# A change to a kernel

A Trainium2 kernel in raw Bass. Each change is traced through the code before it is run; then its result is given, and at the end why.

## The inputs

From the reference program:

~~~python
D_MODEL = 1024
BATCH = 1
SEQ = 512
DEPTH = 1
EPS = 1e-6
NEG = -1e30
A_HEADS = 8
A_KV_HEADS = 2
A_HEAD_DIM = 64
WINDOW = 128
BLOCK = 128
N_BUCKETS = 32
MAX_DISTANCE = 128
B_HEADS = 8
Q_LORA = 384
KV_LORA = 256
NOPE_DIM = 64
ROPE_DIM = 32
V_DIM = 64
ROPE_THETA = 10000.0
A_WIDTH = A_HEADS * A_HEAD_DIM
B_WIDTH = B_HEADS * V_DIM
MIX_WIDTH = A_WIDTH + B_WIDTH
IN_SPLITS = (A_WIDTH, A_KV_HEADS * A_HEAD_DIM, A_KV_HEADS * A_HEAD_DIM, Q_LORA, KV_LORA, ROPE_DIM)
IN_WIDTH = sum(IN_SPLITS)
N_EXPERTS = 16
EXPERT_FF = 1024
CAPACITY_FACTOR = 2
GRID_W = 64
CTX_LEN = 256
N_MIXERS = 2
A_HEADS_2 = 4
A_DK = 128
A_DV = 256
N_DIR = 2
CHUNK = 64
D_FF = 2816
A_PROJ = 2 * A_HEADS_2 * A_DK + A_HEADS_2 * A_DV + D_MODEL + 2 * N_DIR * A_HEADS_2
N_A = sum(1 for i in range(DEPTH) if i % N_MIXERS == 0)
N_B = DEPTH - N_A
_drawn_inputs = setup_inputs
def setup_inputs(seed=0):
    out = dict(first_inputs(seed))
    for name, value in second_inputs(seed + 1).items():
        if name != "x":
            out[name + "_2"] = value
    return out
def setup_inputs(seed=0):
    import zlib
    import numpy as np
    out = dict(_drawn_inputs(seed))
    spreads = {}
    factors = {'a_sink': 8.0,
     'b_mod_2': 3.183,
     'g_mix_2': 3.853,
     'g_ffn_2': 5.35,
     'a_head_gain_2': 8.0,
     'f_b_conv_2': 8.0}
    for name, (base, spread) in spreads.items():
        noise = np.random.default_rng([zlib.crc32(name.encode()), seed]).standard_normal(out[name].shape)
        drawn = base * np.exp(spread * noise) if base else spread * noise
        out[name] = __import__('jax').numpy.asarray(drawn.astype(out[name].dtype))
    for name, factor in factors.items():
        out[name] = (out[name] * factor).astype(out[name].dtype)
    return out
~~~

## The kernel

This version passes the check below. Parts that the changes do not touch are left out, as marked.

~~~python
from contextlib import ExitStack
import math
import numpy as np
import concourse.bass as bass
from concourse import mybir
F32 = mybir.dt.float32
F32R = mybir.dt.float32r
ALU = mybir.AluOpType
ACT = mybir.ActivationFunctionType
AX = mybir.AxisListType
P = 128
S = 512
D = 1024
NT = S // P
KD = D // P
HALF = 512
# ... lines 17 to 21 left out
ZCH = 480
# ... lines 23 to 27 left out
CTXN = 256
NCT = CTXN // P
# ... lines 30 to 33 left out
SLOT = 2048
RINGN = 16
NCHUNK = 24 * PAIRS
RING = 0
W_IN, W_QB, W_KVB, W_O = 0, 11520, 13824, 16384
XR = 24576
PERS = 28672
T16 = 33280
Z = 37376
QKV = 43136
SPARE = 51328
WORDS = 53190
SHARED = {
    "pe_front": "pe_ln1 pe_vec pe_bvec pe_vec2 pe_xT pe_z pe_T",
    "pe_window": "pe_As pe_At pe_Ao pe_mod",
    "pe_latent": "pe_qb pe_kv pe_mc pe_bT pe_Bs pe_Bt pe_Bo pe_on",
    "pe_route": "pe_wo pe_h2T pe_lg pe_affT pe_posT",
# ... lines 51 to 54 left out
    "pe_mlstm": "pe_kr pe_rg pe_mb pe_Ms pe_St pe_Mo pe_yT pe_w2",
    "pe_ffn": "pe_hF pe_up pe_dn",
# ... lines 57 to 63 stand in the diff
    "act_ffn": "cv1 cs gh whi hh fin_a",
    "pool_mlstm": "vone kp dmm qs yo",
    "pool_ffn": "hl gl_lo",
    "dve_stats": "rs1e rs1 stA stA_e stA_r stC_e stC_r st2r st2e st2i rO1 rO3 rs2e rs2 rs3e rs3 rsAe rsA rsMe rsM rs4e rs4 rs5h rs5e rs5",
# ... lines 68 to 74 stand in the diff
    "act_ctx": "ssqc rscs xc hcT vc",
    "pe_ctx": "pe_hcT pe_vc",
# ... lines 77 to 90 left out
    def inc(self, name, key=0, by=1):
        shared = SEM_OF.get(name, name)
        self.count[shared] = self.count.get(shared, 0) + by
        self.here[name, key] = self.count[shared]
        return self.sem(name), by
    def at(self, name, key=0):
        return self.sem(name), self.value(name, key)
# ... lines 98 to 123 left out
def program(nc, I, out, known):
# ... lines 125 to 129 left out
    with ctx:
        M = Marks(nc, ctx, known)
        inc, at = M.inc, M.at
        base = -(-nc.sbuf_base // 32) * 32
        SB = ctx.enter_context(nc.sbuf_tensor("sb", [P, WORDS], F32))
        def place(name, off, n, dtype):
            return nc.alloc_sbuf_tensor_at(name, [P, n], dtype, offset=base + 4 * off)
        R_LOW = place("r_low", 0, 12288, F32R)
        R_MID = place("r_mid", 12288, 12288, F32R)
        R_TOP = place("r_top", T16, 9728, F32R)
# ... lines 140 to 144 left out
        def sb(off, *shape):
            n = int(np.prod(shape))
            v = SB[:, off:off + n]
            if len(shape) == 2:
                return v.rearrange("p (a b) -> p a b", a=shape[0])
            if len(shape) == 3:
                return v.rearrange("p (a b c) -> p a b c", a=shape[0], b=shape[1])
            return v
        def view(v, *shape):
            return v.rearrange("p (a b) -> p a b", a=shape[0])
        def bank(b, n=HALF):
            return PS[:, b * HALF:b * HALF + n]
# ... lines 157 to 170 left out
        ssq, rs = small(16), small(16)
        st = small(NT, 13)
        st2 = small(3, NT, 8)
        mxA, negA, sumA, esA = small(32), small(32), small(32), small(32)
        negB, sumB = small(32), small(32)
        mc = small(2, 48)
# ... lines 177 to 195 left out
        R_MOD = place("r_mod", MODROW, 3 * HALF, F32R)
        assert where[0] <= T16, where[0] - T16
        hot, outside, bvec = modrow[:, 0, :], modrow[:, 1, :], modrow[:, 2, :]
        w_in, w_in_lo, w_in_hi = (view(v[:, 0:KD * 1440], KD) for v in (RAW, R_LOW, R_MID))
        w_qb = sb(W_QB, 3, 768)
        w_kvb = sb(W_KVB, 2, 1024)
        w_o = sb(W_O, KD, D)
        w_mod = [sb(o, 3072) for o in (0, 3072, 6144, W_O, W_O + 3072)]
        x_res = sb(XR, NT, D)
        xT_hi = [place(f"r_xhi{k}", T16 + k * S, S, F32R) for k in range(KD)]
        xT_lo = [place(f"r_xlo{k}", QKV + k * S, S, F32R) for k in range(KD)]
        junk = sb(QKV + 7168, D)
        zsq = sb(XR, NT, QKW)
        zqk = sb(Z, NT, QKW)
        zr = sb(Z + NT * QKW, NT, ZR)
        cqT = sb(Z, 5, S)
        qTa = sb(QKV, 4, S)
        kz = sb(QKV + 2048, 2, S)
        bias = sb(QKV + 4096, AH, 384)
# ... lines 215 to 220 stand in the diff
        pB = [sb(o, S) for o in (SPARE, SPARE + S, SPARE + 2 * S, Z + 4096)]
        pT = [[sb(XR + 2048 * g + 1024 * e, NT, 256) for e in range(2)] for g in range(2)]
        sqB = [sb(XR + 2560, 1280), sb(XR + 1024, 1280)]
        rope_t = sb(XR, 4 * 128)
        qkT_hi, qkT_lo = ([[place(f"r_{part}{j}{h}", o + 1024 * n + 512 * j, S, F32R)[0:BW, :] for j in range(2)]
                           for h, o in enumerate((Z, Z + 2048, RING + 6 * SLOT, RING + 7 * SLOT))] for n, part in enumerate(("bh", "bl")))
# ... lines 227 to 229 left out
        rO = mxA[:, 0:8]
        h2 = sb(Z, NT, D)
        h2T = sb(QKV + 4096, 2, KD, P)
        g2row = sb(QKV + 6144, D)
        junk2 = sb(SPARE + 512, D)
# ... lines 235 to 237 left out
        SLOT_AT = [RING + SLOT * n for n in range(12)] + [T16, T16 + SLOT]
# ... lines 239 to 246 left out
        yehi = place("r_yehi", YEHI, D, F32R)
        yelo = place("r_yelo", YE, D, F32R)
        ye = sb(YE, D)
        xe = place("x_rows", YEHI, D, F32)
        actT = [sb(Z + 4096, 4, P), sb(Z + 5120, 4, P)]
        GT = place("r_gt", SPARE, S, F32R)
        sil = act = sb(SPARE + 512, S)
        onehot = view(place("r_onehot", SPARE + 1024, NT * P, F32R)[:, :], NT)
# ... lines 255 to 258 left out
        kr = sb(MODROW, MH, NT, MDK)
        krc = sb(SPARE, NCT, MH * MDK)
# ... lines 261 to 267 stand in the diff
        Mn_lo = place("r_mnl", QKV + 6656, S, F32R)[0:36, :]
        ident_r = place("r_id", QKV + 7680, 40, F32R)[0:36, :]
        refs = sb(QKV + 7936, 7, 36)[0:36, :, :]
        gates = sb(Z, 5, ALLN)
        osig = sb(Z, NT, D)
        xs = sb(T16, NT, D)
        ym = sb(T16, NT, D)
        decay = [sb(QKV + 4096, 2, S), sb(QKV, 2, S)]
        qs = [sb(QKV + 5120, 2, S), sb(QKV + 1024, 2, S)]
        kp = [sb(o, 2 * 5, MDK).rearrange("p (d t) c -> p d t c", d=2) for o in (Z + 4096, QKV + 2048)]
        def state_at(h, d, i):
            n = 4 * d + i
            if n == 7:
                return sb(SPARE + 1024 + MDX * (h % 2), MDX)
# ... lines 282 to 352 left out
        bank_of = {}
        EXPERT_ORDER = [("g", 0), ("u", 0), ("g", 1), ("u", 1), ("y", 0), ("y", 1)]
        @block.tensor
        def _(pe):
            owner = {}
            turn = [0]
            def claim(b, *freed_by):
                for m in owner.get(b, ()):
                    pe.wait_ge(*at(*m))
                owner[b] = freed_by
                return b
# ... lines 364 to 368 left out
            def split_product(o, a_hi, a_lo, b_hi, b_lo, first, last):
                pe.matmul(o, a_hi, b_hi, start=first, stop=False)
                pe.matmul(o, a_hi, b_lo, start=False, stop=False)
                return pe.matmul(o, a_lo, b_hi, start=False, stop=last)
# ... lines 373 to 394 left out
            for half in range(2):
# ... lines 396 to 398 left out
                for k in range(KD):
# ... lines 400 to 412 left out
                    for i in range(6):
# ... lines 414 to 416 left out
                        tok, col = slice(t * P, (t + 1) * P), slice(c * ZCH, (c + 1) * ZCH)
# ... lines 418 to 520 left out
            def first_heads():
# ... lines 522 to 524 left out
                for t in range(NT):
                    if t == NT - 1:
                        mod_half(14)
                    pe.wait_ge(*at("qk", t))
# ... lines 529 to 534 left out
            def b_scores(u):
                h, n = b_unit(u)
                if u % 2 == 0:
                    pe.wait_ge(*at("ql_b", h))
                    pe.wait_ge(*at("kl_b", h))
# ... lines 540 to 542 left out
                split_product(bank(x), q_hi[:, c], q_lo[:, c], k_hi, k_lo, True, True).then_inc(*inc("pe_Bs", u))
            def b_values(g):
                x = fixed(7, ("Bo", g), ("oTb", g))
                for kk in range(NT):
                    for e in range(2):
                        if kk == 0:
                            pe.wait_ge(*at("ptB", 4 * g + 2 * e + 1))
# ... lines 550 to 553 left out
            def out_squares(i):
                x = fixed(7 if i else 4, ("on", i), ("rO1", i))
                pe.wait_ge(*(at("sumG", 7) if i else at("sumA", 3)))
                for t in range(NT):
                    mm = pe.matmul(bank(x)[:, t:t + 1], sumO[:, i, t * P:(t + 1) * P], ones[:, 0:1], start=True, stop=True)
                mm.then_inc(*inc("pe_on", i))
            pe.wait_ge(*at("kr_ready"))
# ... lines 561 to 565 left out
            for u in range(32):
                if u < 29:
                    b_scores(u + 3)
                x = fixed(3 + u % 2, ("Bt", u), ("ptB", u))
                pe.wait_ge(*at("Bp", u))
# ... lines 571 to 578 left out
                    b_values(u // 4 - 1)
            b_values(7)
# ... lines 581 to 589 stand in the diff
                    pe.wait_ge(*at("xc", tt))
                for k in range(KD):
                    if k % 2 == 0:
                        x = nb(("hcT", k // 2), ("hcT", k + 1), banks=7)
                    for tt in range(NCT):
# ... lines 595 to 598 left out
            def turn_affinities():
                x2 = nb("affT", ("affT", 0), banks=7)
                pe.wait_ge(*at("aff"))
# ... lines 602 to 611 stand in the diff
                        mm = pe.matmul(bank(bank_of["vc", tt]), hcT[:, k, tt * P:(tt + 1) * P], w_vc[:, k, :],
                                       start=(k == 0), stop=(k == KD - 1))
                        if k == KD // 2 - 1 and tt == NCT - 1:
# ... lines 615 to 621 stand in the diff
                    x = nb(("h2T", t, kh), ("h2T_" + "da"[kh], t), banks=7)
                    pe.wait_ge(*at("h2", (t, kh)))
                    for k in range(4):
                        tr = pe.transpose(bank(x)[:, k * P:(k + 1) * P], h2[:, t, (4 * kh + k) * P:(4 * kh + k + 1) * P], ident)
                    tr.then_inc(*inc("pe_h2T", (t, kh)))
            def logits(t):
                pe.wait_ge(*at("h2T_d", t))
                pe.wait_ge(*at("h2T_a", t))
                for k in range(KD):
                    mm = pe.matmul(PS[:, 7 * HALF + 16 * t:7 * HALF + 16 * (t + 1)], h2T[:, t % 2, k, :], wr[:, k, :],
# ... lines 632 to 655 stand in the diff
            for t in range(NT):
                tr = pe.transpose(bank(x)[:, t * 16:(t + 1) * 16], posr.bitcast(F32)[:, t * P:(t + 1) * P], ident[0:16, 0:16])
            tr.then_inc(*inc("pe_posT"))
            def gather(i):
                pe.wait_ge(*at("x_onehot", i))
                for hf in range(2):
                    claim(6 + hf, ("x_xe_" + "da"[hf], i))
                    for t in range(NT):
# ... lines 664 to 666 left out
                        for part in (h2hi, h2lo):
                            mm = pe.matmul(bank(6 + hf), onehot[:, t, :], part[t][:, hf * HALF:(hf + 1) * HALF],
                                           start=(t == 0 and part is h2hi), stop=(t == NT - 1 and part is h2lo))
# ... lines 670 to 1043 left out
        def _(eng):
            act_ = nc.scalar.activation
            def copy(o, i_, scale=1.0, bias=0.0):
                return act_(o, i_, ACT.Identity, bias=bias, scale=scale)
# ... lines 1048 to 1097 left out
            for t in range(NT):
# ... lines 1099 to 1101 left out
                copy(zr[:, t, 0:2 * ZCH - QKW], b[:, QKW - ZCH:ZCH], scale=rs[:, t:t + 1]).then_inc(*inc("z_a", (t, 1)))
# ... lines 1103 to 1130 left out
            def a_exp(b, parts):
                for i in parts:
# ... lines 1133 to 1136 left out
                    act_(t_, t_, ACT.Exp, bias=negA[:, x:x + 1], accum_out=sumA[:, x:x + 1]).then_inc(*inc("Ae", (b, i)))
# ... lines 1138 to 1147 left out
            for b in range(8):
# ... lines 1149 to 1158 left out
                if g == 0 and n >= 2:
                    eng.wait_ge(*at("sumA", n - 2))
# ... lines 1161 to 1166 left out
            eng.wait_ge(*at("krr"))
            eng.wait_ge(*at("As", (7, 3)))
            copy(kb.rearrange("p t (h w) -> p t h w", w=BW)[:, :, :, NOPE:BW],
                 zr[:, :, 768:800].unsqueeze(2).broadcast_to([P, NT, BH, ROPE])).then_inc(*inc("kr_ready"))
            for t in range(NT):
                s_ = sqB[t % 2]
                eng.wait_ge(*at("pe_qb", (t, 0)))
                copy(qb[:, t, 0:384], bank(bank_of["qb", t, 0], 384)).then_inc(*inc("qb_a", t))
                eng.wait_ge(*at("qb_d", t))
                eng.wait_ge(*at("qb_a", t))
# ... lines 1177 to 1182 left out
                copy(vb[:, t, 0:256].rearrange("p (h w) -> p h w", w=VD), src[:, :, NOPE:P]).then_inc(*inc("kv_a", t))
                eng.wait_ge(*at("kv_d", t))
                eng.wait_ge(*at("kv_a", t))
# ... lines 1186 to 1189 left out
            def b_q(h):
                if h >= 4:
                    eng.wait_ge(*at("pe_Bs", 8 * (h // 2 - 2) + 7))
                for j, (name, col) in enumerate((("qh", qcolB[0:BW, :]), ("kh", col2[0:BW, C_BKN:C_BKN + 1]))):
                    eng.wait_ge(*at("pe_bT", (h, j)))
                    x = bank_of["bT", h, j]
                    copy(qkT_hi[h % 4][j], PS[0:BW, x * HALF:(x + 1) * HALF], scale=col).then_inc(*inc(name, h))
            def b_exp(u):
                if u >= 4:
                    eng.wait_ge(*at("pe_Bt", u - 4))
                eng.wait_ge(*at("negB", u))
                act_(pB[u % 4], bank(bank_of["Bs", u]), ACT.Exp, bias=negB[:, u:u + 1],
                     accum_out=sumB[:, u:u + 1]).then_inc(*inc("Be", u))
            def b_out(g):
                eng.wait_ge(*at("pe_Bo", g))
                if g >= 4:
                    eng.wait_ge(*at("sumG", g - 2))
                act_(sqG[:, g % 2, :] if g >= 2 else sumO[:, 1, 256 * g:256 * g + 256], bank(bank_of["Bo", g], 256),
# ... lines 1208 to 1213 stand in the diff
                eng.wait_ge(*at("pe_mod", 15))
                copy(modrow[:, r, :], bank(5 + r)).then_inc(*inc("modrow", r))
            b_exp(0)
            b_exp(1)
            for u in range(32):
# ... lines 1219 to 1224 left out
                copy(pT[g % 2][j // 2][:, :, j % 2 * P:(j % 2 + 1) * P],
                     bank(bank_of["Bt", u]).rearrange("p (k q) -> p k q", k=NT)).then_inc(*inc("ptB", u))
                if u % 8 in (1, 4) and u < 24:
# ... lines 1228 to 1234 stand in the diff
                eng.wait_ge(*at("pe_h2T", (t, 1)))
                if t >= 2:
                    eng.wait_ge(*at("pe_lg", t - 2))
                copy(h2T[:, t % 2, 4:8, :], bank(bank_of["h2T", t, 1]).rearrange("p (k q) -> p k q", k=4)).then_inc(*inc("h2T_a", t))
                copy(h2hi[t][:, :], h2[:, t, :]).then_inc(*inc("h2hi", t))
            for t in range(NT):
                if t == NT - 1:
                    for k in range(KD):
                        eng.wait_ge(*at("pe_hcT", k // 2))
# ... lines 1244 to 1251 stand in the diff
                for hf in range(2):
                    eng.wait_ge(*at("x1", (t, 1, hf)))
                    act_(junk2[:, hf * HALF:(hf + 1) * HALF], x_res[:, t, hf * HALF:(hf + 1) * HALF], ACT.Square,
# ... lines 1255 to 1260 stand in the diff
                        if tt:
                            eng.wait_ge(*at("ssqc", tt - 1))
                        act_(sb(SLOT_AT[7], D), xc[tt], ACT.Square, accum_out=ssq[:, 12 + tt:13 + tt]).then_inc(*inc("ssqc", tt))
                if t == 1:
                    eng.wait_ge(*at("rsc"))
                    for tt in range(NCT):
                        copy(xc[tt], xc[tt], scale=rs[:, 12 + tt:13 + tt]).then_inc(*inc("xc", tt))
            h2_evac(3)
            eng.wait_ge(*at("lgm"))
# ... lines 1270 to 1272 left out
            for tt in range(NCT):
                eng.wait_ge(*at("pe_vc", tt))
# ... lines 1275 to 1316 left out
            for t in range(NT):
# ... lines 1318 to 1320 left out
                act_(sb(T16, D), x_res[:, t, :], ACT.Square, accum_out=ssq[:, 8 + t:9 + t]).then_inc(*inc("ssq3", t))
                if t == 1:
                    eng.wait_ge(*at("rs3", 0))
                    copy(xn[:, 0, :], x_res[:, 0, :], scale=rs[:, 8:9]).then_inc(*inc("xn_a", 0))
                eng.wait_ge(*at("rs3e", t))
                act_(rs[:, 8 + t:9 + t], rs[:, 8 + t:9 + t], ACT.Sqrt).then_inc(*inc("rs3s", t))
            eng.wait_ge(*at("rs3", NT - 1))
            copy(xn[:, NT - 1, HALF:D], x_res[:, NT - 1, HALF:D], scale=rs[:, 11:12]).then_inc(*inc("xn_a", NT - 1))
            def h_cols(k):
                eng.wait_ge(*at("pe_hT", k))
                act_(hT_x[k], bank(bank_of["hT", k]), ACT.Identity, scale=gs1[:, k:k + 1], bias=mc[:, 0, k:k + 1]).then_inc(*inc("hT_a", k))
# ... lines 1332 to 1541 left out
        def _(eng):
            ve = nc.vector
            def mean_eps(o, i_, n):
                return ve.tensor_scalar(o, i_, 1.0 / n, EPS, ALU.mult, ALU.add)
# ... lines 1546 to 1608 left out
            ve.tensor_tensor(kr, kr, st[:, :, 12:13].broadcast_to([P, NT, ROPE]), ALU.mult).then_inc(*inc("kr0"))
# ... lines 1610 to 1615 left out
            def a_soft1(b):
# ... lines 1617 to 1631 left out
                ve.tensor_tensor(esA[:, x], sink[:, 4 * g:4 * g + 4], negA[:, x], ALU.add).then_inc(*inc("esA0", b))
            def sum_a(n):
                eng.wait_ge(*at("sqA", 2 * n + 1))
                ve.tensor_reduce(sumO[:, 0, n * P:(n + 1) * P], sqA[:, n % 2, :, :].rearrange("p k q -> p q k"), AX.X,
                                 ALU.add).then_inc(*inc("sumA", n))
            eng.wait_ge(*at("bias_in"))
            a_soft1(0)
            for b in range(8):
# ... lines 1640 to 1644 left out
                ve.tensor_tensor(esA[:, x], esA[:, x], sumA[:, x], ALU.add).then_inc(*inc("Aden", b))
                eng.wait_ge(*at("Aden", b))
                ve.reciprocal(esA[:, x], esA[:, x]).then_inc(*inc("Arec", b))
# ... lines 1648 to 1660 left out
            eng.wait_ge(*at("kr0"))
            rotate(ve, rope_t, kr[:, :, 0:16], kr[:, :, 16:32], [tabk[:, j, :, :] for j in range(4)], (NT, 16), "krr", 0).then_inc(*inc("krr"))
            sum_a(3)
            def l_queries(t):
                eng.wait_ge(*at("pe_qb", (t, 1)))
                ve.tensor_copy(qb[:, t, 384:768], bank(bank_of["qb", t, 1], 384)).then_inc(*inc("qb_d", t))
# ... lines 1667 to 1671 left out
            def l_keys(t):
# ... lines 1673 to 1675 left out
                ve.tensor_copy(vb[:, t, 256:512].rearrange("p (h w) -> p h w", w=VD), src[:, :, NOPE:P]).then_inc(*inc("kv_d", t))
            def l_key_sums(t):
                eng.wait_ge(*at("sqBk", t))
                ve.tensor_reduce(st2[:, 1, t, :], sqB[t % 2][:, 768:1280].rearrange("p (h w) -> p h w", w=NOPE), AX.X,
                                 ALU.add).then_inc(*inc("st2r", t))
                eng.wait_ge(*at("st2r", t))
                mean_eps(st2[:, 0:2, t, :], st2[:, 0:2, t, :], NOPE)
                mean_eps(st2[:, 2, t, :], st2[:, 2, t, :], ROPE).then_inc(*inc("st2e", t))
            def l_norm(t):
                eng.wait_ge(*at("st2s", t))
                ve.reciprocal(st2[:, :, t, :], st2[:, :, t, :]).then_inc(*inc("st2i", t))
# ... lines 1687 to 1690 left out
                a.then_inc(*inc("qkn", t))
            def l_rotate(t):
                q3 = qb[:, t, :].rearrange("p (h w) -> p h w", w=BW)
                eng.wait_ge(*at("qkn", t))
                rotate(ve, rope_t, q3[:, :, NOPE:NOPE + 16], q3[:, :, NOPE + 16:BW],
                       [tabq[:, j, t, :].unsqueeze(1).broadcast_to([P, BH, 16]) for j in range(4)], (BH, 16), "qrr", t).then_inc(*inc("qk", t))
# ... lines 1697 to 1707 left out
            def mod_cols():
                for r in range(3):
                    eng.wait_ge(*at("pe_mc", r))
                    src = bank(bank_of["mc", r]).rearrange("p (q j w) -> p j q w", q=4, j=4)
                    for v in range(2):
                        a = ve.tensor_tensor(mc[:, v, 16 * r:16 * r + 16].rearrange("p (j q) -> p j q", j=4), src[:, :, :, v],
                                             col1[:, C_BMOD + 16 * r:C_BMOD + 16 * r + 16].rearrange("p (j q) -> p j q", j=4), ALU.add)
                    a.then_inc(*inc("mc", r))
                eng.wait_ge(*at("mc", 2))
                for o, sc, g in ((gs1, mc[:, 0, 8:16], C_GMIX), (gsc, mc[:, 1, 8:16], C_GMIX), (gs2, mc[:, 0, 32:40], C_GFFN)):
                    a = ve.scalar_tensor_tensor(o, sc, 1.0, col1[:, g:g + 8], ALU.add, ALU.mult)
                a.then_inc(*inc("gcols"))
            def b_rest(h):
                for j, (name, col) in enumerate((("q", qcolB[0:BW, :]), ("k", col2[0:BW, C_BKN:C_BKN + 1]))):
                    eng.wait_ge(*at(name + "h", h))
                    x = bank_of["bT", h, j]
                    ve.scalar_tensor_tensor(qkT_lo[h % 4][j], PS[0:BW, x * HALF:(x + 1) * HALF], col,
                                            qkT_hi[h % 4][j].bitcast(F32), ALU.mult, ALU.subtract).then_inc(*inc(name + "l_b", h))
# ... lines 1726 to 1731 stand in the diff
                if g >= 4:
                    eng.wait_ge(*at("sumG", g - 2))
                ve.tensor_tensor(o, o, sqG[:, g % 2, :], ALU.add).then_inc(*inc("sumG", g))
# ... lines 1735 to 1737 left out
            mean_eps(rO[:, 0:4], bank(bank_of["on", 0], 4), HALF).then_inc(*inc("rO1", 0))
            def b_normalise(u):
                eng.wait_ge(*at("Be", u))
                ve.reciprocal(sumB[:, u:u + 1], sumB[:, u:u + 1]).then_inc(*inc("Brec", u))
                eng.wait_ge(*at("Brec", u))
                ve.tensor_scalar(pB[u % 4], pB[u % 4], sumB[:, u:u + 1], None, ALU.mult).then_inc(*inc("Bp", u))
# ... lines 1744 to 1746 left out
            for u in range(32):
# ... lines 1748 to 1752 left out
                    b_rest(u // 8 * 2 + u % 8 // 5 + 2)
                if u >= 16 and u % 4 == 0:
# ... lines 1755 to 1762 stand in the diff
            ve.reciprocal(rO, rO).then_inc(*inc("rO3"))
            eng.wait_ge(*at("rO3"))
            eng.wait_ge(*at("x_again"))
            eng.wait_ge(*at("g2_in"))
            def h2_evac(t):
                eng.wait_ge(*at("pe_h2T", (t, 0)))
                if t >= 2:
                    eng.wait_ge(*at("pe_lg", t - 2))
                ve.tensor_copy(h2T[:, t % 2, 0:4, :], bank(bank_of["h2T", t, 0]).rearrange("p (k q) -> p k q", k=4)).then_inc(*inc("h2T_d", t))
            def h2_rest(t):
# ... lines 1773 to 1800 stand in the diff
                eng.wait_ge(*at("rs2s", t))
                ve.reciprocal(rs[:, c], rs[:, c]).then_inc(*inc("rs2", t))
                eng.wait_ge(*at("rs2", t))
# ... lines 1804 to 1809 stand in the diff
            ve.tensor_reduce(sm4[:, 0:4], lgt, AX.X, ALU.max).then_inc(*inc("lgx"))
            eng.wait_ge(*at("lgx"))
            ve.tensor_tensor(tmp64, lgt, sm4[:, 0:4].unsqueeze(2).broadcast_to([P, NT, 16]), ALU.subtract).then_inc(*inc("lgm"))
            eng.wait_ge(*at("lge"))
            ve.tensor_reduce(sm4[:, 4:8], tmp64, AX.X, ALU.add).then_inc(*inc("lgs"))
            eng.wait_ge(*at("lgs"))
            ve.reciprocal(sm4[:, 4:8], sm4[:, 4:8]).then_inc(*inc("lgr"))
            eng.wait_ge(*at("lgr"))
            ve.tensor_tensor(aff, tmp64, sm4[:, 4:8].unsqueeze(2).broadcast_to([P, NT, 16]), ALU.mult).then_inc(*inc("aff"))
            h2_rest(3)
# ... lines 1820 to 1829 left out
            ve.tensor_tensor_scan(scan16, ones[0:16, 0:1].broadcast_to([16, S]), sel, 0.0, ALU.mult, ALU.add).then_inc(*inc("slots"))
# ... lines 1831 to 1865 left out
            def add_rows(i, n):
# ... lines 1867 to 1869 left out
                ve.tensor_tensor(o, o, bank(scatter_bank(i, n)), ALU.add).then_inc(*inc("x_add", (i, n)))
# ... lines 1871 to 1873 left out
            for i in range(PAIRS):
# ... lines 1875 to 1892 left out
                for hf in range(2):
                    s_ = slice(hf * HALF, (hf + 1) * HALF)
                    eng.wait_ge(*at("x_yhi", (i, hf)))
                    ve.scalar_tensor_tensor(yelo[:, s_], ye[:, s_], gcol[:, i % 2:i % 2 + 1], yehi[:, s_].bitcast(F32),
                                            ALU.mult, ALU.subtract).then_inc(*inc("x_ylo", (i, hf)))
            def rest_of_wg():
                eng.wait_ge(*at("wg_hi"))
                ve.tensor_tensor(wg_lo, wg, wg_hi.bitcast(F32), ALU.subtract).then_inc(*inc("wg_lo"))
                ve.memset(gsel, 0.0).then_inc(*inc("gsel0"))
                eng.wait_ge(*at("gsel0"))
                ve.tensor_reduce(gsel.rearrange("p (q c) -> p q c", c=32)[:, :, 0:4],
                                 ident[0:32, 0:32].rearrange("p (j q c) -> p q c j", j=2, q=4), AX.X, ALU.add).then_inc(*inc("gsel"))
            def rs3_mean(t):
                eng.wait_ge(*at("ssq3", t))
                mean_eps(rs[:, 8 + t:9 + t], ssq[:, 8 + t:9 + t], D).then_inc(*inc("rs3e", t))
            def xn_rows(t):
                eng.wait_ge(*at("rs3s", t))
                ve.reciprocal(rs[:, 8 + t:9 + t], rs[:, 8 + t:9 + t]).then_inc(*inc("rs3", t))
# ... lines 1911 to 1914 left out
                ve.tensor_scalar(xn[:, t, 0:n], x_res[:, t, 0:n], rs[:, 8 + t:9 + t], None, ALU.mult).then_inc(*inc("xs", t))
            def rest_of_proj(n):
                eng.wait_ge(*at("phi", n))
                ve.tensor_tensor(p_lo(n), p_raw(n), p_hi(n).bitcast(F32), ALU.subtract).then_inc(*inc("plo", n))
# ... lines 1919 to 1971 left out
                ve.tensor_tensor_scan(TM, CC, CC, 0.0, ALU.max, ALU.max).then_inc(*inc("mm"))
# ... lines 1973 to 2215 left out
        def _(eng):
# ... lines 2217 to 2243 left out
            eng.wait_ge(*at("vc", NCT - 1))
# ... lines 2245 to 2247 left out
            eng.tensor_tensor(p_lo(0), p_raw(0), p_hi(0).bitcast(F32), ALU.subtract).then_inc(*inc("plo0"))
            for k in range(0, KD, 2):
                eng.wait_ge(*at("hT_h", k))
                eng.tensor_tensor(hT_lo[k], hT_x[k], hT_hi[k].bitcast(F32), ALU.subtract).then_inc(*inc("hT_l", k))
            for k in range(0, KD, 2):
                eng.wait_ge(*at("hcT_h", k))
                eng.tensor_tensor(hcT_lo[k], hcT_x[k], hcT_hi[k].bitcast(F32), ALU.subtract).then_inc(*inc("hcT_l", k))
# ... lines 2255 to 2258 left out
            def m_scaled_keys(h):
                if h >= 2:
                    eng.wait_ge(*at("pe_St", (h - 2, 1, 3)))
                for d in range(2):
                    eng.tensor_tensor(kp[h % 2][:, d, 0:NCT, :], krc[:, :, h * MDK:(h + 1) * MDK],
                                      acol[:, 0:NCT, d, h:h + 1].broadcast_to([P, NCT, MDK]), ALU.mult)
                    eng.tensor_tensor(kp[h % 2][:, d, NCT:5, :], kr[:, h, d:d + 3, :],
                                      acol[:, NCT + d:5 + d, d, h:h + 1].broadcast_to([P, 3, MDK]), ALU.mult).then_inc(*inc("kp", (h, d)))
# ... lines 2267 to 2293 left out
            for a in range(2):
                cols = slice(256 * a, 256 * a + 256)
                for k in range(0, KD, 2):
                    eng.wait_ge(*at("hh", (a, k)))
                    eng.tensor_tensor(hF_lo[k][:, cols], hF_x[k][:, cols], hF_hi[k][:, cols].bitcast(F32), ALU.subtract).then_inc(*inc("hl", (a, k)))
            for f in range(NF):
                eng.wait_ge(*at("gh", f))
                eng.tensor_tensor(g_lo(f), conv[:, f % 3, :], g_hi(f).bitcast(F32), ALU.subtract).then_inc(*inc("gl_lo", f))
        @block.sync
        def _(sp):
            sp.dma_start(SB[:, PERS:PERS + P + CAP + 1 + 128], I["const_a"]).then_inc(*inc("const_in", 0, 16))
            xv = I["x"].rearrange("a (t p) d -> p (a t) d", p=P)
            for t in range(NT):
                sp.dma_start(x_res[:, t, :], xv[:, t, :]).then_inc(*inc(f"x_in{t}", 0, 16))
# ... lines 2308 to 2318 left out
            for m in range(16):
# ... lines 2320 to 2323 left out
                if m >= 5:
                    sp.wait_ge(*at("pe_mod", m - 5))
                sp.dma_start(w_mod[m % 5], wm[:, m // 2, (m % 2) * 3072:(m % 2 + 1) * 3072]).then_inc(*inc(f"w_mod{m % 5}", m, 16))
            sp.wait_ge(*at("pe_mod", 14))
            sp.dma_start(w_o, I["w_o"].rearrange("a (k p) n -> p (a k) n", p=P)).then_inc(*inc("w_o", 0, 16))
            experts = [I[n].rearrange("a e (c p j) f -> (a e) c p (j f)", p=P, j=4) for n in ("w_gate", "w_up", "w_down")]
            def expert_load(c):
                kind, e = EXPERT_ORDER[c % 24 // 4]
                s = c % RINGN
                rows = experts["guy".index(kind)][c // 24 * 2 + e, c % 4 // 2]
                if c >= RINGN:
                    sp.wait_ge(*at("x_used", c + 1 - RINGN))
                if RING_AT[s + 1] == RING_AT[s] + SLOT:
                    sp.dma_start(sb(RING_AT[s], 2 * SLOT), rows).then_inc(*inc(f"w_slot{s // 2}", c, 16))
# ... lines 2338 to 2346 stand in the diff
            for r, j4, i in GATE_AT:
                sp.dma_start(bmrow[32 * j4:32 * j4 + 1, r - 1, :], I["b_mod_2"][:, (4 * r + j4) * HALF:(4 * r + j4 + 1) * HALF]).then_inc(*inc("bmod_in", 0, 16))
# ... lines 2349 to 2370 stand in the diff
                expert_load(c)
            ow = I["a_w_out_2"].rearrange("a (k p) n -> p (a k) n", p=P)
# ... lines 2373 to 2376 left out
            def piece(n):
                dst = view(w_raw(n - 8), KD)
# ... lines 2379 to 2384 left out
                else:
                    f0 = 4 * PIECES[n - 8][1]
                    nf = min(4, NF - f0)
                    sp.dma_start(view(w_raw(n - 8), 4)[:, 0:nf, :], dwn[:, f0:f0 + nf, :]).then_inc(*inc(f"big{n % 3}", n, 16))
            dwn = I["f_w_down_2"].rearrange("a (f p) n -> p (a f) n", p=P)
            for n, (kind, j) in enumerate(PROJ):
# ... lines 2391 to 2395 left out
                sp.dma_start(view(p_raw(n), KD), aw[:, :, lo:lo + 256]).then_inc(*inc(f"proj{n % 3}", n, 16))
# ... lines 2397 to 2401 left out
            for i in range(2):
                sp.dma_start(view(wo2_raw[i], KD), ow[:, :, i * HALF:(i + 1) * HALF]).then_inc(*inc(f"w2_in{i}", 0, 16))
# ... lines 2404 to 2412 left out
            for t in range(NT):
# ... lines 2414 to 2417 left out
                sp.dma_start(ov[:, t, lo:D], x_res[:, t, lo:D]).then_inc(*inc("out", 0, 16))
# ... lines 2419 to 2438 left out
~~~

## The check

Each version is built for the chip and then run in the instruction-level simulator with its race detector on. The run must end, and the outputs must be finite and agree with the reference within bounds. A version can fail by a data race, a semaphore race, a deadlock, NaN or inf, wrong values, a read of memory that it has not written, or a refusal by the build. The simulator fills memory that was never written with NaN and refuses most reads of bytes that still belong to an earlier tile.

## Change 1, to the kernel above

~~~diff
--- before.py
+++ after.py
@@ -57,7 +57,7 @@
     "act_stats": "ssq1 rs1s sqBq sqBk st2s sqA sqG rO2 ssq2 rs2s ssq3 rs3s rsAs rsMs ssq4 rs4s ssq5 rs5s",
     "act_front": "warm csil xT_h wi_h z_a zsqA zsqC stA_s stC_s zc qT_a kz",
     "act_window": "Ae Aes ptA_a oTa modrow",
-    "act_latent": "qb_a kv_a kr_ready qh kh Be ptB oTb",
+    "act_latent": "woh oTh qb_a kv_a kr_ready qh kh Be ptB oTb",
     "act_router": "h2T_a h2hi lge affT",
     "act_proj": "xn_a hT_a gpl gpc hT_h hcT_h phi wg_hi gexp gln kl kc v_a kr acol floor osig",
     "act_mlstm": "cnh gb bb D C0 yf ym yn_a yT_h w2hi",
@@ -68,7 +68,7 @@
     "dve_setup": "csil0 ones cols0 cols cols2 bvec qcols",
     "dve_front": "xT_l wi_l z_d zqk qT_d cT",
     "dve_window": "As negA esA0 Aden Arec Ap ptA_d sumA",
-    "dve_latent": "qb_d kv_d kr0 krr_t krr qkn qrr_t qk mc gcols sumG ql_b kl_b negB Brec Bp",
+    "dve_latent": "wol oTl qb_d kv_d kr0 krr_t krr qkn qrr_t qk mc gcols sumG ql_b kl_b negB Brec Bp",
     "dve_router": "x1 rs2h h2 h2T_d h2lo lgx lgm lgs lgr aff topk sel slots pos posT",
     "pool_proj": "plo0 hT_l hcT_l g0",
     "dve_ctx": "rsce rsc",
@@ -215,6 +215,12 @@
         pA = sb(XR, 8, 384)
         ptA = sb(T16 + 2048, 4, 384)
         oT = sb(T16, KD, S)
+        wo_hi, wo_lo = view(R_LOW[:, 0:KD * D], KD), view(R_MID[:, 4096:4096 + KD * D], KD)
+        oT_hi = [R_LOW[:, 8192 + k * S:8192 + (k + 1) * S] for k in range(4)] \
+            + [place(f"r_oh{k}", o, S, F32R)[:, :] for k, o in enumerate((Z + 4096, Z + 4608, Z + 5120, SPARE))]
+        oT_lo = [R_TOP[:, k * S:(k + 1) * S] for k in range(KD)]
+        oT_x = view(place("x_ot", T16, KD * S, F32)[:, :], KD)
+        wo_raw = view(place("raw_o", W_O, KD * D, F32)[:, :], KD)
         qb = sb(QKV, NT, 768)
         kb = sb(QKV + 3072, NT, 768)
         vb = sb(QKV + 6144, NT, 512)
@@ -261,7 +267,7 @@
         xc = [sb(SLOT_AT[6], D), sb(SLOT_AT[6] + D, D)]
         hcT = sb(SLOT_AT[7], KD, CTXN)
         vc = sb(SLOT_AT[6], NCT, HALF)
-        w_vc = sb(SLOT_AT[10], KD, HALF)
+        w_vc = sb(SLOT_AT[0], KD, HALF)
         xn = sb(12288, NT, D)
         Mn = sb(QKV + 7168, S)[0:36, :]
         Mn_hi = place("r_mnh", QKV + 6144, S, F32R)[0:36, :]
@@ -581,9 +587,13 @@
             def out_product(t, part):
                 for hf in range(2):
                     x = nb(("wo", t, part, hf), ("x1", (t, part, hf)), banks=7)
+                    tok, col = slice(t * P, (t + 1) * P), slice(hf * HALF, (hf + 1) * HALF)
                     for k in range(4 * part, 4 * part + 4):
-                        mm = pe.matmul(bank(x), oT[:, k, t * P:(t + 1) * P], w_o[:, k, hf * HALF:(hf + 1) * HALF],
-                                       start=(k == 4 * part), stop=(k == 4 * part + 3))
+                        if t == 0 and hf == 0:
+                            pe.wait_ge(*at("wol", k))
+                            pe.wait_ge(*at("oTl", k))
+                        mm = split_product(bank(x), oT_hi[k][:, tok], oT_lo[k][:, tok], wo_hi[:, k, col], wo_lo[:, k, col],
+                                           k == 4 * part, k == 4 * part + 3)
                     mm.then_inc(*inc("pe_wo", (t, part, hf)))
             def turn_context():
                 for tt in range(NCT):
@@ -602,10 +612,10 @@
                 for t in range(NT):
                     tr = pe.transpose(PS[0:16, x2 * HALF + t * P:x2 * HALF + (t + 1) * P], aff[:, t, :], ident)
                 tr.then_inc(*inc("pe_affT"))
-            def context_values():
+            def context_values(ks):
                 pe.wait_ge(*at("w_vc"))
                 pe.wait_ge(*at("hcT", KD - 1))
-                for k in range(KD):
+                for k in ks:
                     for tt in range(NCT):
                         if k == 0:
                             nb(("vc", tt), ("vc", tt), banks=7)
@@ -615,7 +625,7 @@
                             mm.then_inc(*inc("pe_vc", "half"))
                         if k == KD - 1:
                             mm.then_inc(*inc("pe_vc", tt))
-                        if k == 0 and tt == 0:
+                        if k == 1 and tt == 0:
                             turn_affinities()
             def turn_h2(t):
                 for kh in range(2):
@@ -632,24 +642,24 @@
                                    start=(k == 0), stop=(k == KD - 1))
                 mm.then_inc(*inc("pe_lg", t))
             pe.wait_ge(*at("wr_in"))
-            pe.wait_ge(*at("w_o"))
+            for t in range(NT):
+                out_product(t, 0)
+                if t == 0:
+                    out_squares(1)
+            claim(7, ("lgm", 0))
             for t in range(NT):
                 if t == NT - 1:
                     turn_context()
-                out_product(t, 0)
-                if t == 0:
-                    out_squares(1)
-                    pe.wait_ge(*at("oTb", 7))
-                if t == 1:
-                    claim(7, ("lgm", 0))
+                out_product(t, 1)
                 if t:
                     turn_h2(t - 1)
-                out_product(t, 1)
-                if t:
-                    logits(t - 1)
+                if t > 1:
+                    logits(t - 2)
+            context_values(range(1))
             turn_h2(3)
+            logits(2)
             logits(3)
-            context_values()
+            context_values(range(1, KD))
             x = nb("posT", ("posT", 0), banks=7)
             keep_busy(x, 1)
             pe.wait_ge(*at("pos"))
@@ -1208,6 +1218,13 @@
                      ACT.Square).then_inc(*inc("sqG", g))
                 copy(oT[:, 4 + g // 2, g % 2 * 256:(g % 2 + 1) * 256], bank(bank_of["Bo", g], 256),
                      scale=col1[:, C_OB + g // 2:C_OB + g // 2 + 1]).then_inc(*inc("oTb", g))
+            def o_round(k):
+                if k < 4:
+                    eng.wait_ge(*at("sumA", 3))
+                copy(oT_hi[k], oT_x[:, k, :]).then_inc(*inc("oTh", k))
+            def wo_round(k):
+                eng.wait_ge(*at("w_o"))
+                copy(wo_hi[:, k, :], wo_raw[:, k, :]).then_inc(*inc("woh", k))
             b_q(0)
             b_q(1)
             for r in range(3):
@@ -1228,7 +1245,14 @@
                     b_q(u // 8 * 2 + u % 8 // 4 + 2)
                 if j == 2 and g:
                     b_out(g - 1)
+                if 7 <= u < 29 and u % 3 == 1:
+                    wo_round((u - 7) // 3)
+                if u in (8, 11, 14, 17):
+                    o_round((u - 8) // 3)
             b_out(7)
+            eng.wait_ge(*at("oTb", 7))
+            for k in range(4, KD):
+                o_round(k)
             eng.wait_ge(*at("rO1", 1))
             act_(rO, rO, ACT.Sqrt).then_inc(*inc("rO2"))
             def h2_evac(t):
@@ -1244,8 +1268,6 @@
                         o = k % 2 * CTXN
                         act_(hcT[:, k, :], bank(bank_of["hcT", k // 2])[:, o:o + CTXN], ACT.Identity, scale=gsc[:, k:k + 1],
                              bias=mc[:, 1, k:k + 1]).then_inc(*inc("hcT", k))
-                if t:
-                    h2_evac(t - 1)
                 if t == 1:
                     eng.wait_ge(*at("rsce"))
                     act_(rs[:, 12:14], rs[:, 12:14], ACT.Sqrt).then_inc(*inc("rscs"))
@@ -1255,6 +1277,8 @@
                          accum_out=ssq[:, 4 + 2 * t + hf:5 + 2 * t + hf]).then_inc(*inc("ssq2", (t, hf)))
                 eng.wait_ge(*at("rs2e", t))
                 act_(rs[:, 4 + t:5 + t], rs[:, 4 + t:5 + t], ACT.Sqrt).then_inc(*inc("rs2s", t))
+                if t:
+                    h2_evac(t - 1)
                 if t == 0:
                     eng.wait_ge(*at("xc_in"))
                     for tt in range(NCT):
@@ -1726,6 +1750,12 @@
             def b_max(u):
                 eng.wait_ge(*at("pe_Bs", u))
                 ve.tensor_reduce(negB[:, u:u + 1], bank(bank_of["Bs", u]), AX.X, ALU.max, negate=True).then_inc(*inc("negB", u))
+            def o_rest(k):
+                eng.wait_ge(*at("oTh", k))
+                ve.tensor_tensor(oT_lo[k], oT_x[:, k, :], oT_hi[k].bitcast(F32), ALU.subtract).then_inc(*inc("oTl", k))
+            def wo_rest(k):
+                eng.wait_ge(*at("woh", k))
+                ve.tensor_tensor(wo_lo[:, k, :], wo_raw[:, k, :], wo_hi[:, k, :].bitcast(F32), ALU.subtract).then_inc(*inc("wol", k))
             def sum_b(g):
                 o = sumO[:, 1, g % 2 * 256:(g % 2 + 1) * 256]
                 eng.wait_ge(*at("sqG", g))
@@ -1755,8 +1785,14 @@
                     sum_b(u // 4 - 2)
                 if u == 24:
                     mod_cols()
+                if u >= 9 and u % 3 == 0:
+                    wo_rest((u - 9) // 3)
+                if u in (10, 13, 16, 19):
+                    o_rest((u - 10) // 3)
             sum_b(6)
             sum_b(7)
+            for k in range(4, KD):
+                o_rest(k)
             eng.wait_ge(*at("pe_on", 1))
             mean_eps(rO[:, 4:8], bank(7, 4), HALF).then_inc(*inc("rO1", 1))
             eng.wait_ge(*at("rO2"))
@@ -1773,28 +1809,29 @@
                 eng.wait_ge(*at("pe_h2T", (t, 1)))
                 eng.wait_ge(*at("h2hi", t))
                 ve.tensor_tensor(h2lo[t][:, :], h2[:, t, :], h2hi[t][:, :].bitcast(F32), ALU.subtract).then_inc(*inc("h2lo", t))
+            def x1_add(t, part, hf):
+                o = x_res[:, t, hf * HALF:(hf + 1) * HALF]
+                if part:
+                    eng.wait_ge(*at("x1", (t, 0, hf)))
+                eng.wait_ge(*at("pe_wo", (t, part, hf)))
+                ve.scalar_tensor_tensor(o, bank(bank_of["wo", t, part, hf]), rO[:, 4 * part + t:4 * part + t + 1], o,
+                                        ALU.mult, ALU.add).then_inc(*inc("x1", (t, part, hf)))
+            for t in range(NT):
+                for hf in range(2):
+                    x1_add(t, 0, hf)
             for t in range(NT):
                 c = slice(4 + t, 5 + t)
-                for part in range(2):
-                    for hf in range(2):
-                        o = x_res[:, t, hf * HALF:(hf + 1) * HALF]
-                        if part:
-                            eng.wait_ge(*at("x1", (t, 0, hf)))
-                        eng.wait_ge(*at("pe_wo", (t, part, hf)))
-                        ve.scalar_tensor_tensor(o, bank(bank_of["wo", t, part, hf]), rO[:, 4 * part + t:4 * part + t + 1], o,
-                                                ALU.mult, ALU.add).then_inc(*inc("x1", (t, part, hf)))
-                        if part and hf == 0:
-                            eng.wait_ge(*at("ssq2", (t, 0)))
-                            mean_eps(rs[:, c], ssq[:, 4 + 2 * t:5 + 2 * t], D).then_inc(*inc("rs2h", t))
-                    if t and not part:
-                        h2_evac(t - 1)
-                        h2_rest(t - 1)
-                    if t == 1 and not part:
-                        eng.wait_ge(*at("ssqc", NCT - 1))
-                        mean_eps(rs[:, 12:14], ssq[:, 12:14], D).then_inc(*inc("rsce"))
-                    if t == 1 and part:
-                        eng.wait_ge(*at("rscs"))
-                        ve.reciprocal(rs[:, 12:14], rs[:, 12:14]).then_inc(*inc("rsc"))
+                if t == 1:
+                    eng.wait_ge(*at("ssqc", NCT - 1))
+                    mean_eps(rs[:, 12:14], ssq[:, 12:14], D).then_inc(*inc("rsce"))
+                for hf in range(2):
+                    x1_add(t, 1, hf)
+                    if hf == 0:
+                        eng.wait_ge(*at("ssq2", (t, 0)))
+                        mean_eps(rs[:, c], ssq[:, 4 + 2 * t:5 + 2 * t], D).then_inc(*inc("rs2h", t))
+                if t == 1:
+                    eng.wait_ge(*at("rscs"))
+                    ve.reciprocal(rs[:, 12:14], rs[:, 12:14]).then_inc(*inc("rsc"))
                 eng.wait_ge(*at("rs2h", t))
                 eng.wait_ge(*at("ssq2", (t, 1)))
                 ve.scalar_tensor_tensor(rs[:, c], ssq[:, 5 + 2 * t:6 + 2 * t], 1.0 / D, rs[:, c], ALU.mult, ALU.add).then_inc(*inc("rs2e", t))
@@ -1804,6 +1841,9 @@
                 for hf in range(2):
                     s_ = slice(hf * HALF, (hf + 1) * HALF)
                     ve.scalar_tensor_tensor(h2[:, t, s_], x_res[:, t, s_], rs[:, c], g2row[:, s_], ALU.mult, ALU.mult).then_inc(*inc("h2", (t, hf)))
+                if t:
+                    h2_evac(t - 1)
+                    h2_rest(t - 1)
             h2_evac(3)
             eng.wait_ge(*at("pe_lg", 3))
             lgt = bank(7, 64).rearrange("p (t e) -> p t e", t=NT)
@@ -2338,9 +2378,6 @@
                 else:
                     for i in range(2):
                         sp.dma_start(sb(RING_AT[s + i], SLOT), rows[:, i * SLOT:(i + 1) * SLOT]).then_inc(*inc(f"w_slot{s // 2}", c, 16))
-            sp.wait_ge(*at("pe_mod", 15))
-            for c in (6, 8):
-                expert_load(c)
             sp.wait_ge(*at("pe_Bo", 7))
             sp.dma_start(x_res, xv).then_inc(*inc("x_again", 0, 16))
             sp.dma_start(g2row, I["ln2_g"].broadcast_to([P, D])).then_inc(*inc("g2_in", 0, 16))
@@ -2349,22 +2386,24 @@
             sp.wait_ge(*at("pe_on", 1))
             for t in range(NCT):
                 sp.dma_start(xc[t], I["ctx_2"][0, t * P:(t + 1) * P, :]).then_inc(*inc("xc_in", 0, 16))
-            expert_load(10)
             aw = I["a_w_in_2"].rearrange("a (k p) n -> p (a k) n", p=P)
-            sp.wait_ge(*at("pe_wo", (3, 1, 1)))
+            sp.wait_ge(*at("pe_wo", (3, 0, 1)))
             sp.dma_start(w_vc, aw[:, :, 1024:1024 + HALF]).then_inc(*inc("w_vc", 0, 16))
             sp.dma_start(wg, I["a_w_in_2"].rearrange("a (k p) n -> p (a k) n", p=P)[:, :, 3072:3088]).then_inc(*inc("wg_in", 0, 16))
+            for c in (14, 10):
+                expert_load(c)
             sp.wait_ge(*at("gate_row"))
             for r, j4, i in GATE_AT:
                 sp.dma_start(gate_dram[i // 2:i // 2 + 1, (i % 2) * HALF:(i % 2 + 1) * HALF], modrow[32 * j4:32 * j4 + 1, r, :]).then_inc(*inc("gate_out", 0, 16))
-            for c in (14, 2):
+            sp.wait_ge(*at("pe_wo", (3, 1, 1)))
+            for c in (0, 2, 8):
                 expert_load(c)
             sp.wait_ge(*at("gate_out"))
             sp.wait_ge(*at("h2", (NT - 1, 1)))
             expert_load(4)
+            sp.wait_ge(*at("pe_vc", NCT - 1))
+            expert_load(6)
             sp.wait_ge(*at("hc_out"))
-            sp.wait_ge(*at("pe_vc", NCT - 1))
-            expert_load(0)
             sp.wait_ge(*at("vc_out"))
             expert_load(12)
             for c in range(RINGN, NCHUNK, 2):
~~~

### Trace

1. Hunks in order.
- `act_latent` gains `woh oTh`, and `dve_latent` gains `wol oTl`.
- New views: `wo_hi` R_LOW words 0..8192; `wo_lo` R_MID 4096.., i.e. words 16384..24576; `oT_hi[0..3]` words 8192..10240; `oT_hi[4..7]` at Z+4096, Z+4608, Z+5120, SPARE; `oT_lo` R_TOP words T16..T16+4096; `oT_x` at T16; `wo_raw` at W_O.
- `w_vc` moves from slot 10 (20480) to slot 0 (words 0..4096).
- `out_product` uses `split_product` and waits `wol`, `oTl` at t=0, hf=0.
- `context_values` takes `ks`; `turn_affinities` moves to k==1.
- The PE order becomes all part 0, then all part 1; the `w_o` and `oTb 7` waits go.
- ACT gains `o_round` and `wo_round`; `h2_evac(t-1)` moves later.
- DVE gains `o_rest`, `wo_rest` and `x1_add`, reordered.
- SP: expert loads reordered; the `w_vc` DMA now waits `pe_wo (3,0,1)` instead of `(3,1,1)`.

2. Do the rounding loops cover every k? ACT `7 <= u < 29 and u % 3 == 1` gives u=7,10,...,28, so k=0..7. DVE `u >= 9 and u % 3 == 0` gives u=9..30, so k=0..7, each after its ACT partner. `o_round` at u=8,11,14,17 and `o_rest` at u=10,13,16,19 give k=0..3; k=4..7 follow the loops. All eight of each are produced.

3. Are `wo_hi` and `oT_hi[0..3]` free when first written? Words 0..9216 held `w_mod[0..2]`, and 11520 onwards `w_qb`, `w_kvb`. `wo_round` waits `w_o`, issued after `sp.wait_ge(*at("pe_mod", 14))`. Load m=15 goes to `w_mod[0]`; ACT waits `pe_mod 15` in the `modrow` loop before `b_exp(0)`, so that reader is done. `oT_hi[0..3]` ends at 10240, below W_QB. `qkT` for heads 2, 3 lies at 12288..16384, just under `wo_lo`. No overlap there.

4. In-place remainders. `wo_lo` and `wo_raw` are the same words, as are `oT_lo[k]` and `oT_x[:, k]`; each DVE subtract is elementwise with identical patterns and waits on `woh`/`oTh`, the last other reader of the raw values. `o_round(k<4)` waits `sumA 3`; the lines with the `oTa` copies are left out. `b_out` writes `oT[:, 4+g//2]`, disjoint from k<4.

5. `oT_hi[4..7]` alias `pB[3]` (Z+4096), `pB[0]` (SPARE) and Z+4608..Z+5632. They are written after `b_out(7)`, which waits `pe_Bo 7`, after every `pe_Bt` transpose reading `pB`. The wait `oTb 7` orders the reads of `oT_x`. `h2` spans Z..Z+4096 and stops short; `junk2` starts at SPARE+512, past `oT_hi[7]`. These stay intact.

6. `w_vc` against `wo_hi`. `w_vc = sb(SLOT_AT[0], KD, HALF)` is 8×512 = 4096 words at 0. `wo_hi` is viewed with a=8, so each k is 1024 words: k=0..3 are words 0..4096, k=4..7 are 4096..8192. Does the DMA overwrite weights still needed? Part 0 reads `range(0, 4)`; part 1 reads k=4..7 only. The DMA follows `sp.wait_ge(*at("pe_wo", (3, 0, 1)))`, the increment on the last part-0 matmul. The Trainium skill, TensorE page, states that matmuls complete in program order, so all part-0 reads are done. The overlap is closed exactly by that wait.

7. Expert loads against the W_O operands. `RING_AT` is left out; the old code gives constraints. Old `expert_load(0)` followed `pe_vc` with `w_vc` at slots 10-11, so c=0 lands at 20480..24576 (`wo_lo` k=4..7). Old c=6 and 8 loaded at `pe_mod 15`; new c=6 follows `pe_vc NCT-1`, consistent with c=6 on slots 0-1, the new `w_vc`, and c=8 on 4096..8192 (`wo_hi` k=4..7). New c=0, 2, 8 follow `pe_wo (3,1,1)`, after all W_O reads. New c=14 and 10 follow only `pe_wo (3,0,1)`. Old c=14 needed the end of W_O reads, so it plausibly covers `w_o` words 16384..20480 (part-0 `wo_lo`) with c=2 at T16 or the like; old c=10 loaded at `pe_on 1`, plausibly 8192..12288, holding `oT_hi[0..3]`, part 0 only. If c=14 were at T16 it would clobber `oT_lo[4..7]`; the table deciding this is not printed.

8. PE cycle check, part 0. PE: `out_product(0,0)` claims two banks freed by `x1 (0,0,hf)`, then `out_squares(1)` waits `sumG 7`. DVE `x1_add` needs `rO3`, needing `rO2`, `rO1 1`, `pe_on 1`; DVE runs `o_rest(4..7)` first, which needs ACT `o_round(4..7)` after `b_out(7)`, needing only `pe_Bo 7`. With 7 rotating banks, eight part-0 claims reuse a bank only after `pe_on 1` is issued. `claim(7, ("lgm",0))` waits `rO1 1`. No cycle.

9. Part 1. PE order: out(0,1); out(1,1), turn_h2(0); out(2,1), turn_h2(1), logits(0); turn_context, out(3,1), turn_h2(2), logits(1). DVE trip 1: `rsce` waits `ssqc 1` (ACT trip 0, after `xc_in`, after `pe_on 1`), `x1 (1,1,·)`, `h2(1)`, then `h2_evac(0)`. Trip 3 of DVE: `x1 (3,1)`, `h2(3)`, `h2_evac(2)` waits `pe_lg 0`. Bank rotation with period 7: claims from out(0,1): wo01a, wo01b, wo11a, wo11b, h0a, h0b, wo21a (7), then wo21b, h1a, h1b, hc0 reuse wo banks of t≤1; hc1 reuses h0a (`h2T_d 0`, DVE trip 1), hc2 h0b (`h2T_a 0`), hc3 wo21a; wo31a reuses wo21b, wo31b h1a (`h2T_d 1`, DVE trip 2), h2a h1b (ACT trip 2), h2b hc0 (`hcT 1`, start of ACT trip 3). All are reachable earlier.

10. Tail. `context_values(range(1))` claims vc0, vc1 over hc1, hc2; turn_h2(3) takes hc3 and wo31a; `affT` takes wo31b; `posT` takes h2a. No vc bank is reclaimed mid-group, so the `start=(k == 0)` group survives the interleaving; bank 7 logits are separate. `hcT 7` comes at the start of ACT trip 3, needing only `pe_hcT`. ACT `h2_evac(2)` waits `pe_h2T (2,1)` and `pe_lg 0`, both earlier. `h2_evac(3)` waits `pe_lg 1`; `logits(2)` needs `h2T` 2, `logits(3)` needs `h2T` 3 in slot 1, freed by `pe_lg 1`. `turn_affinities` at k==1 comes after logits(3), which `aff` needs. `w_vc` needs only `pe_wo (3,0,1)`. The chain resolves.

11. `h2hi`/`h2lo` and `wg` placements are left out; `h2hi[0]` is written after out(1,1) only, so a placement on part-1 operands would race, but the printed lines do not show one. The removed `w_o` wait is carried by `woh`→`wol`; the removed `oTb 7` wait by `oTh`→`oTl`. F32R outputs from ACT and DVE with F32 inputs feed matmuls as F32R pairs, with 128-column stationaries and 512 output columns, within one bank. Shared semaphores gain increments from a single engine each.

12. Weighing. No printed line shows a race, cycle or unwritten read. The riskiest new access is the `w_vc` DMA over `wo_hi` k=0..3, closed by `sp.wait_ge(*at("pe_wo", (3, 0, 1)))`. Residual risk lies in unprinted placements (`RING_AT` for c=14, `wg`, `h2hi`). The forecast is a pass.

Verdict before the run: it passes the check (chance of passing: 62 in 100).

### Result

The version read memory that it had not written, or went out of bounds.

~~~text
RuntimeError: Attempt to read data for sbuf tensor raw_o_79 (id: 37) accessed memory that's potentially conflicting with
  - sb (line 134, 
~~~

## Trying a fix

The message, which is cut after `line 134, `, refuses a read through `raw_o`, the name placed for `wo_raw`, on bytes held by `sb`, the tensor `SB`. The load `sp.dma_start(w_o, ...)` writes those words through `w_o = sb(W_O, KD, D)`. The first `wo_round` then reads them through `wo_raw`, a separate tensor at the same offset that nothing ever writes. The line `wo_raw = view(place("raw_o", ...))` set this off. The line for `oT_x` repeats the slip: `b_out` writes `oT`, while `o_round` and `o_rest` read `x_ot`. A repair must read through the tensor that was written. Aliasing both names does that without touching writers, some likely in left-out lines. The printed pair `ye`, `yelo` already uses an `sb` input with an F32R output on the same words.

~~~diff
--- before.py
+++ after.py
@@ -220,6 +220,6 @@
             + [place(f"r_oh{k}", o, S, F32R)[:, :] for k, o in enumerate((Z + 4096, Z + 4608, Z + 5120, SPARE))]
         oT_lo = [R_TOP[:, k * S:(k + 1) * S] for k in range(KD)]
-        oT_x = view(place("x_ot", T16, KD * S, F32)[:, :], KD)
-        wo_raw = view(place("raw_o", W_O, KD * D, F32)[:, :], KD)
+        oT_x = oT
+        wo_raw = w_o
         qb = sb(QKV, NT, 768)
         kb = sb(QKV + 3072, NT, 768)
~~~

Both raw operands are now read through `SB`, which the load and the evacuations write, and their shapes and words are unchanged. Each remainder overwrites only its own k, so later k still belong to `SB`; the halves of `yelo` follow the same pattern. No space or semaphore count changes. The stop came early, so a second fault may be hidden: the order of the `oTa` copies before `o_round`, or the left-out `RING_AT`. A pass is the likelier outcome. Chance of passing: 77 in 100.

The patched version was refused by the build.

~~~text
DOES NOT COMPILE: (TensorTensor: I-9707)Source Kernel "kernel:"File "kernel.py",line 1758 [INTERNAL_ERROR] [NCC_IBIR228] State buffer allocation failed: total size of tensors that need to be allocated in state buffer to execute I-9707 exceeds state buffer per-partition capacity.
Total accessed bytes per partition: 311072
Tensor details:
sb: 212760 Bytes per Partition and total of: 27233280 Bytes in SB
r_low_49: 49152 Bytes per Partition and total of: 6291456 Bytes in SB
r_mid_50: 49152 Bytes per Partition and total of: 6291456 Bytes in SB
SB partition size: 229376
[cut]
~~~

### A second try, on top of the first

The first try met the mixed names, but its patch fell short: the build now refuses an instruction, and whether the first message is cured was not run. `wo_rest` takes `wo_raw` from `sb`, `wo_hi` from `R_LOW` and writes `R_MID`. The build adds whole tensors, 212760 + 49152 + 49152 bytes, reported as 311072 against 229376. `wo_round` and `o_rest` exceed it likewise, whereas the placed `yehi` and `yelo` are small. A repair needs one small tensor per raw operand, for writer and reader alike. Placing `w_o` and `oT` themselves does so: `wo_raw` and `oT_x` already alias them, and the load, `b_out` and any left-out writer of `oT` follow the name. `wo_rest` then counts 32768 + 98304 bytes.

~~~diff
--- before.py
+++ after.py
@@ -200,5 +200,5 @@
         w_qb = sb(W_QB, 3, 768)
         w_kvb = sb(W_KVB, 2, 1024)
-        w_o = sb(W_O, KD, D)
+        w_o = view(place("raw_o", W_O, KD * D, F32)[:, :], KD)
         w_mod = [sb(o, 3072) for o in (0, 3072, 6144, W_O, W_O + 3072)]
         x_res = sb(XR, NT, D)
@@ -215,5 +215,5 @@
         pA = sb(XR, 8, 384)
         ptA = sb(T16 + 2048, 4, 384)
-        oT = sb(T16, KD, S)
+        oT = view(place("x_ot", T16, KD * S, F32)[:, :], KD)
         wo_hi, wo_lo = view(R_LOW[:, 0:KD * D], KD), view(R_MID[:, 4096:4096 + KD * D], KD)
         oT_hi = [R_LOW[:, 8192 + k * S:8192 + (k + 1) * S] for k in range(4)] \
~~~

Writers and readers now share `raw_o` and `x_ot`, so both the ownership refusal and the size refusal should go. `o_rest` counts at most 16384 + 49152 + 38912 bytes. If `col1` lies in `sb` and the tensor of a scale operand counts whole too, `b_out` counts 212760 + 16384 = 229144 bytes, only 232 under 229376, and the reported total carried 8 bytes of padding. A left-out `oT` reader or a race hidden so far could still fail, yet a pass remains more likely. Chance of passing: 77 in 100.

The patched version passed the check.

The pass confirms that placing `w_o` and `oT` themselves answers both messages. No run tested the two lines apart, and the patched version was not run on a chip. Words, waits and overlaps stay as the change had them, so the patch only quiets the check and gives up nothing. "A repair needs one small tensor per raw operand" is false: with the raw operands in `sb`, smaller placed pieces of `wo_hi` and `wo_lo` would also fit, 212760 + 4096 + 4096 bytes for one k. `oT_hi[0..3]` and `oT_lo` would need placed pieces too, since `R_TOP` alone adds 38912 bytes to `sb`. That form was not run.

## Why change 1 failed

The check's description gives the first rule: most reads under one tensor name are refused while the bytes still belong to another. Before the change, the load and the matmuls both used `w_o`, so owner and reader matched.

The build gave a second rule after the first try: among the operands of a TensorTensor such as `wo_rest`, each tensor in SBUF counts whole, however small the slice, and the total must fit one SBUF partition.

Addresses and waits are the same in the failing and the patched version, so the repair cures a naming mismatch, not an ordering fault. Only the checker objects: both names cover the same words, and `eng.wait_ge(*at("w_o"))` waits for the full 16, which the Trainium skill's DMA page gives as all data landed (not run on a chip).

The trace in hindsight. Step 1 listed `oT_x` and `wo_raw` under "New views", but both are separate tensors made by `place`, which calls `nc.alloc_sbuf_tensor_at`. Step 3 confirmed that "`wo_round` waits `w_o`". Step 4 noted that "`wo_lo` and `wo_raw` are the same words". Both steps compared addresses and order only, assuming that bytes written under one name can be read under another. No step asked who writes under the new names. Step 12's "No printed line shows a race, cycle or unwritten read" is therefore false by this check's rule: the mismatch of names, which the simulator reports as such a read, stands in the printed lines.

The loop counts in step 2 and the bank rotation in steps 9 and 10 recount correctly, the latter if `nb`, which is not printed, hands out its seven banks in turn. Step 7's "so c=0 lands at 20480..24576" is an inference, not a printed fact. Step 8's "needing only `pe_Bo 7`" is false: for g >= 4 `b_out` also waits `at("sumG", g - 2)`, so `b_out(7)` needs `sumG 5` as well; this did not cause the failure.

The residual risks of step 12, `RING_AT` for c=14, `wg` and `h2hi`, raised no message in the patched version, which passed.

To carry over. When a change places a new tensor over bytes that an existing tensor covers, find the instruction that writes those bytes under the new name before its first read. A matching address and a correct wait do not satisfy this simulator's ownership check. When a repair changes the name an instruction reads, also add up the whole tensors that the instruction then touches.
